# A change to a kernel

A Trainium2 kernel in raw Bass. Each change is traced through the code before it is run; then its result is given, and at the end why.

## The inputs

From the reference program:

~~~python
D_MODEL = 2048
BATCH = 1
SEQ = 256
DEPTH = 2
CHUNK = 64
N_A = DEPTH // 2
N_B = DEPTH - N_A
POOL_WINDOWS = (2, 4, 8, 16)
N_POOL_GROUPS = len(POOL_WINDOWS)
POOL_GC = D_MODEL // N_POOL_GROUPS
HEAD_DIM = 64
N_HEADS = D_MODEL // HEAD_DIM
KV_HEADS = N_HEADS // 8
GROUP = N_HEADS // KV_HEADS
WINDOW = 128
WIN_CHUNKS = WINDOW // CHUNK
ROT_DIM = HEAD_DIM // 4
ROPE_THETA = 500000.0
D_FF = ((8 * D_MODEL // 3 + 255) // 256) * 256
EPS = 1e-5
NEG = -1e30
kernel_name = "yoco_pool_swa_sink_hybrid"
_drawn_inputs = setup_inputs
def setup_inputs(seed: int = 0) -> dict:
    key = jax.random.key(seed)
    ks = jax.random.split(key, 16)
    f32 = jnp.float32
    D, F = D_MODEL, D_FF
    nrm = lambda k, shape, fan: jax.random.normal(k, shape, f32) * (fan ** -0.5)
    gain = lambda k, shape: 1.0 + 0.02 * jax.random.normal(k, shape, f32)
    return {
        "x": jax.random.normal(ks[0], (BATCH, SEQ, D), f32),
        "pool_norm": gain(ks[1], (N_A, D)),
        "pool_w": nrm(ks[2], (N_A, N_POOL_GROUPS, POOL_GC, POOL_GC), POOL_GC),
        "pool_b": 0.02 * jax.random.normal(ks[3], (N_A, N_POOL_GROUPS, POOL_GC), f32),
        "pool_scale": 0.5 + 0.1 * jax.random.normal(ks[4], (N_A, D), f32),
        "kv_norm": gain(ks[5], (D,)),
        "w_kv": nrm(ks[6], (D, 2 * KV_HEADS * HEAD_DIM), D),
        "attn_norm": gain(ks[7], (N_B, D)),
        "w_q": nrm(ks[8], (N_B, D, N_HEADS * HEAD_DIM), D),
        "sinks": jax.random.normal(ks[9], (N_B, N_HEADS), f32),
        "w_o": nrm(ks[10], (N_B, N_HEADS * HEAD_DIM, D), N_HEADS * HEAD_DIM),
        "ffn_norm": gain(ks[11], (DEPTH, D)),
        "w_gate": nrm(ks[12], (DEPTH, D, F), D),
        "w_up": nrm(ks[13], (DEPTH, D, F), D),
        "w_down": nrm(ks[14], (DEPTH, F, D), F),
        "final_norm": gain(ks[15], (D,)),
    }
def setup_inputs(seed=0):
    import zlib
    import numpy as np
    out = dict(_drawn_inputs(seed))
    spreads = {}
    factors = {'pool_norm': 5.41,
     'pool_b': 4.382,
     'kv_norm': 8.0,
     'attn_norm': 8.0,
     'sinks': 8.0,
     'ffn_norm': 2.925,
     'final_norm': 2.751}
    for name, (base, spread) in spreads.items():
        noise = np.random.default_rng([zlib.crc32(name.encode()), seed]).standard_normal(out[name].shape)
        drawn = base * np.exp(spread * noise) if base else spread * noise
        out[name] = __import__('jax').numpy.asarray(drawn.astype(out[name].dtype))
    for name, factor in factors.items():
        out[name] = (out[name] * factor).astype(out[name].dtype)
    return out
~~~

## The kernel

This version passes the check below. Parts that the changes do not touch are left out, as marked.

~~~python
from contextlib import ExitStack
from dataclasses import dataclass
import numpy as np
import concourse.bass as bass
from concourse import mybir
F32 = mybir.dt.float32
F32R = mybir.dt.float32r
ALU = mybir.AluOpType
ACT = mybir.ActivationFunctionType
AX_X = mybir.AxisListType.X
P = 128
D = 2048
S = 256
F = 5632
C = 512
T = S // P
KD = D // P
KF = F // P
NBLK = D // C
NFB = F // C
WINDOWS = (2, 4, 8, 16)
CHUNK = 64
NCH = S // CHUNK
# ... lines 24 to 32 left out
RING = 4
# ... lines 34 to 37 left out
    for k0, a, b in loads:
        out += [(k0, a, 0), (k0 + a, b, a * C)]
    return out
UNITS_D = units_of(LOADS_D)
UNITS_F = units_of(LOADS_F)
UD, UF = len(UNITS_D), len(UNITS_F)
SUM_TURNS = NFB - 2
SUM_UNITS = 19
FORMS = ("B11", "B21", "T1", "T2", "T3", "T4", "B22")
HALF = {"B11": (0, 0), "B21": (0, 2 * C), "T1": (1, 0), "T2": (1, 0), "T3": (0, 0), "T4": (0, 2 * C), "B22": (1, 2 * C)}
# ... lines 48 to 50 left out
class Load:
# ... lines 52 to 55 left out
    ready: int
    first: int
@dataclass
class Unit:
# ... lines 60 to 64 left out
    load: Load
    second: object
    off: int
    opens: tuple
    closes: tuple
class DownPlan:
    def __init__(self, sets, order):
        self.units, self.loads = [], []
        before = [-16 + 2 * (slot + 4) + 2 for slot in range(RING)]
# ... lines 74 to 99 left out
        for key in sorted(needs, key=lambda key: (needs[key][0], key[2])):
# ... lines 101 to 111 left out
            loads[key] = Load(slot, block, k, count[slot], before[slot], needs[key][0])
            self.loads.append(loads[key])
            before[slot] = 1 + max(n for n in needs[key]
                                   if kind == "own" or m == 0 and where[n][1] in ("B11", "B21", "T3", "T4")
                                   or m == 1 and where[n][1] not in ("B11", "B21"))
        self.loads.sort(key=lambda one: (one.ready, one.first, one.slot))
# ... lines 118 to 120 left out
        for n, (pair, form, n_set, m, k) in enumerate(where):
            if form == "own":
                dst = [(pair, m, t) for t in range(T)]
            else:
                dst = [(pair, {"B21": (0, 0), "T4": (0, 1), "B22": (1, 0)}.get(form, form))]
# ... lines 126 to 131 left out
        for n, (pair, form, n_set, m, k) in enumerate(where):
            if form == "own":
                load, second, off = loads[pair, "own", m, k // 4 * 4], None, k % 4 * C
            else:
                slot, off = HALF[form]
                load, second = loads[pair, "sum", slot, 4 * n_set], loads[pair, "sum", 1, 4 * n_set]
            self.units.append(Unit(pair, form, n_set, m, k, load, second, off,
                                   tuple(opened[d] == n for d in banks[n]), tuple(closed[d] == n for d in banks[n])))
        self.steps = (len(self.units) + RING - 1) // RING * RING
    def steps_of(self, n):
        return 1 if n + 1 < len(self.units) else self.steps - n
DOWN = [DownPlan(DOWN_SETS[l], DOWN_ORDER[l]) for l in range(2)]
@dataclass
class Lap:
# ... lines 146 to 150 left out
    def units(self, i=0):
        more = (SUM_UNITS - 16) * SUM_TURNS * self.layers + (DOWN[0].steps - 4 * UF) * self.downs
        return 8 * self.n + (more + i)
    def loads(self, slot):
        more = (-1 if slot < 2 else 1) * SUM_TURNS * self.layers + (DOWN[0].count[slot] - 4 * UF // 8) * self.downs
        return self.n + more
LAP_POOL = Lap(0, 0)
LAP_GU = [Lap(1, 0), Lap(44, 1, 1)]
LAP_GU_END = [Lap(21, 1), Lap(64, 2, 1)]
LAP_DOWN = [Lap(23, 1), Lap(66, 2, 1)]
# ... lines 161 to 168 stand in the diff
P1, P5, P6, P7 = 4, 5, 6, 7
JOB_GU = [4, 39]
JOB_DOWN = [26, 61]
JOB_KV = 30
JOB_Q = 31
# ... lines 174 to 187 left out
def trunk(nc, x, pool_w, pool_rows, pool_scale, w_kv, w_q, w_o, w_gate, w_up, w_down, final_norm,
# ... lines 189 to 198 left out
    with ExitStack() as ctx:
# ... lines 200 to 214 left out
        common = at("common", [P, T, C], F32, o_lo + 4 * (KF - 8) * S)
        s_lo = at("s_lo", [P, 4, 2, P], F32R, o_lo + 4 * (KF - 4) * S)
        s_f = at("s_f", [P, 4, 2, P], F32, o_lo + 4 * (KF - 4) * S)
# ... lines 218 to 220 left out
        raw, _ = place("raw", [P, RING, 4 * C], F32)
# ... lines 222 to 284 left out
        def sem(name):
            return ctx.enter_context(nc.semaphore(name))
        raw_in = [sem(f"raw_in{i}") for i in range(RING)]
        hi_ready = sem("hi_ready")
        unit_ready = sem("unit_ready")
# ... lines 290 to 293 left out
        t_free = [sem(f"t_free{b}") for b in range(2)]
        xt_full = sem("xt_full")
        xt_hi = sem("xt_hi")
        xt_lo = sem("xt_lo")
        quad_full = sem("quad_full")
# ... lines 299 to 304 stand in the diff
        d_sum = sem("d_sum")
        d_copied = sem("d_copied")
        pair_step = sem("pair_step")
        banks_free = sem("banks_free")
        p1_copied = sem("p1_copied")
        common_step = sem("common_step")
        gate_sum = sem("gate_sum")
        sums_free = sem("sums_free")
# ... lines 313 to 361 left out
        def turn_lap(l, j):
            return LAP_GU[l] if j == 0 else LAP_GU_END[l]
        def sum_units(l, j):
            return SUM_UNITS * j + ((LAP_GU[l] + 2).units() - SUM_UNITS)
# ... lines 366 to 386 left out
        def _(sp):
            for t in range(T):
                for half in range(2):
                    cols = slice(half * D // 2, (half + 1) * D // 2)
                    sp.dma_start(h[:, t, cols], x_v[:, t, cols]).then_inc(x_in[2 * t + half], 16)
# ... lines 392 to 399 stand in the diff
                sp.dma_start(raw[:, slot, 0:tiles * C].rearrange("p (k n) -> p k n", k=tiles),
                             w[:, k0:k0 + tiles, bass.ds(col, C)]).then_inc(raw_in[slot], 16)
# ... lines 402 to 408 stand in the diff
                                          (1, up_v[l], 0, -SUM_UNITS + AT["B22"] + 1),
                                          (2, gate_v[l], 1, -SUM_UNITS + AT["up", 5] + 1),
                                          (3, gate_v[l], 2, 0),
                                          (2, gate_v[l], 3, AT["gate", 3] + 1),
                                          (3, up_v[l], 1, AT["gate", 5] + 1),
                                          (2, up_v[l], 2, AT["gate", 7] + 1),
                                          (3, up_v[l], 3, AT["up", 3] + 1)):
                    sp.wait_ge(unit_ready, before + ready)
                    sp.dma_start(raw[:, slot, :].rearrange("p (k n) -> p k n", k=4),
                                 w[:, 4 * i:4 * i + 4, bass.ds(j * C, C)]).then_inc(raw_in[slot], 16)
            def load_down(l):
                for one in DOWN[l].loads:
                    sp.wait_ge(unit_ready, LAP_DOWN[l].units(one.ready))
                    sp.dma_start(raw[:, one.slot, :].rearrange("p (k n) -> p k n", k=4),
                                 down_v[l][:, one.k0:one.k0 + 4, one.block * C:(one.block + 1) * C]
                                 ).then_inc(raw_in[one.slot], 16)
            sp.dma_start(raw[:, 0, 0:2 * C].rearrange("p (k n) -> p k n", k=2),
                         pool_v[0][:, 0:2, :]).then_inc(raw_in[0], 16)
            sp.dma_start(band[:, 1:, :], bands[:, 1:, :]).then_inc(band_in, 16)
            sp.dma_start(raw[:, 0, 2 * C:4 * C].rearrange("p (k n) -> p k n", k=2),
                         pool_v[0][:, 2:4, :]).then_inc(half_in, 16)
            for g in range(1, NBLK):
                load(LAP_POOL, g, pool_v[g], 0, 4, 0)
# ... lines 432 to 437 left out
            with sp.Fori(1, NFB - 1) as j:
                load_sum_turn(0, j)
            load_gate_up(0, NFB - 1)
            load_down(0)
            for i, (k0, a, c) in enumerate(LOADS_D):
                load(LAP_KV, i, kv_v, k0, a + c, 0)
            with sp.Fori(0, GROUPS) as g:
                for i, (k0, a, c) in enumerate(LOADS_D):
                    load(LAP_Q + g, i, q_v, k0, a + c, g * C)
            for n in range(0, 16, 2):
                job, i = O_FIRST[n]
                load(LAP_O, n // 2, o_v, 2 * i, 4, job * C)
            with sp.Fori(2, NBLK) as b:
                for i, (k0, a, c) in enumerate(LOADS_D):
                    load(LAP_O + b, i, o_v, k0, a + c, b * C)
            load_gate_up(1, 0)
            with sp.Fori(1, NFB - 1) as j:
                load_sum_turn(1, j)
            load_gate_up(1, NFB - 1)
# ... lines 457 to 466 left out
        def _(ac):
            def round_hi(lap, i, tiles, off, gain=None, k0=0, shift=0):
                if i % 2 == 0:
                    ac.wait_ge(raw_in[(i // 2) % RING], 16 * (lap.loads((i // 2) % RING) + i // 8 + 1))
                used = lap.units(i - RING + 1 + shift)
                if not isinstance(used, int) or used > 0:
                    ac.wait_ge(unit_used, used)
                slot = raw[:, (i // 2) % RING, off:off + tiles * C]
# ... lines 475 to 504 left out
            def quad_move(l, j, n, quad=quad):
                if n == 0:
                    ac.wait_ge(quad_full, NFB * l + j + 1)
# ... lines 508 to 514 left out
            def act_hi(l, j):
                ac.wait_ge(at_full, NFB * l + j + 1)
# ... lines 517 to 541 left out
            def gate_out(l, j):
                job = JOB_GU[l] + 2 * j
                ac.wait_ge(unit_used, turn_lap(l, j).units(UD))
# ... lines 545 to 573 left out
                if i in (1, 5, 7):
                    mix_hi_part((i + 1) // 2 if i == 1 else (i - 1) // 2)
            turn_hi(FILL_POOL, xT_hi, 0, G_FFN0)
            squares(0, 0, 0, hblk)
            def sum_turn(l, j):
                before = sum_units(l, j)
# ... lines 580 to 593 stand in the diff
                        off = UNITS_D[unit[1]][2]
                        if unit == first_of:
                            ac.wait_ge(raw_in[slot], 16 * sum_loads(l, j, slot, nth))
                    nc.scalar.activation(w_hi[:, n % RING, :], raw[:, slot, off:off + 2 * C],
                                         ACT.Copy).then_inc(hi_ready, 1)
# ... lines 599 to 603 left out
                    if n == 10:
                        ac.wait_ge(job_out, 2 * j + JOB_GU[l])
                        nc.scalar.activation(common[:, 0, :], acc[:, P1, :], ACT.Copy).then_inc(p1_copied, 1)
                ac.wait_ge(gate_sum, SUM_TURNS * l + j)
# ... lines 608 to 610 left out
            def gate_up(l, j, first):
                lap = turn_lap(l, j)
                for i in range(2 * UD):
                    k0, tiles, off = UNITS_D[i % UD]
                    round_hi(lap, i, tiles, off, shift=1 if not first and i < SUM_UNITS % RING else 0)
# ... lines 616 to 634 left out
                    if first and i == 14:
                        ac.wait_ge(s_step, 5 * (l + 1))
                        nc.scalar.activation(s_hi[:, :, :, :], s_f[:, :, :, :], ACT.Copy).then_inc(s_rounded, 1)
            def down(l):
                plan, before = DOWN[l], LAP_DOWN[l].units()
                for n, unit in enumerate(plan.units):
                    ac.wait_ge(unit_used, before + n - RING + 1)
                    if n == unit.load.first or unit.form == "B22":
                        ac.wait_ge(raw_in[unit.load.slot], 16 * (LAP_DOWN[l].loads(unit.load.slot) + unit.load.nth))
                    if unit.form[0] == "T":
                        ac.wait_ge(d_sum, 4 * (sets_before(l, unit.pair) + unit.n_set) + int(unit.form[1]))
                    nc.scalar.activation(w_hi[:, n % RING, :], raw[:, unit.load.slot, unit.off:unit.off + 2 * C],
                                         ACT.Copy).then_inc(hi_ready, plan.steps_of(n))
                    if 3 <= n - UP_AT[l] < 11:
                        quad_move(l, NFB - 1, n - UP_AT[l] - 3, last_quad[l])
                    if n == UP_AT[l] + 11:
                        act_hi(l, NFB - 1)
# ... lines 652 to 656 left out
                    for p in range(2):
                        if n == plan.last_sum[p] + 3:
                            ac.wait_ge(unit_used, before + plan.last_sum[p] + 1)
                            if p == 0:
                                ac.wait_ge(at_full, NFB * (l + 1))
# ... lines 662 to 676 left out
            with ac.Fori(1, NFB - 1) as j:
                sum_turn(0, j)
            gate_up(0, NFB - 1, False)
            down(0)
            def exps(item):
# ... lines 682 to 685 left out
                if item >= 2:
                    before, half = (item - 2) // NCH, ((item - 2) % NCH) // 2
                    ac.wait_ge(t_full[e], FILL_G + FILL_Q * before + 1 + half + 1)
# ... lines 689 to 751 left out
            for g in range(GROUPS):
                for i, (k0, tiles, off) in enumerate(UNITS_D):
                    round_hi(LAP_Q + g, i, tiles, off, G_ATTN, k0)
                    if i == 2:
                        ac.wait_ge(unit_used, (LAP_Q + g).units())
# ... lines 757 to 775 left out
            for n, (job, i) in enumerate(O_FIRST):
                k0, tiles, off = UNITS_D[i]
                round_hi(LAP_O, n, tiles, (n % 2) * 2 * C)
                if n == 2:
                    ac.wait_ge(unit_used, LAP_O.units())
# ... lines 781 to 813 left out
        def _(ve):
            def split_lo(lap, i, tiles, off, gain=None, k0=0):
                ve.wait_ge(hi_ready, lap.units(i + 1))
                slot = raw[:, (i // 2) % RING, off:off + tiles * C]
                if gain is None:
                    nc.vector.tensor_tensor(w_lo[:, i % RING, 0:tiles * C], slot,
                                            w_hi[:, i % RING, 0:tiles * C].bitcast(F32),
                                            ALU.subtract).then_inc(unit_ready, 1)
# ... lines 822 to 827 left out
                last.then_inc(unit_ready, 1)
            def lo_of(dst, hi, src, gain, k):
                return nc.vector.scalar_tensor_tensor(out=dst[:, k, :], in0=src, scalar=gains[:, gain, k:k + 1],
                                                      in1=hi[:, k, :].bitcast(F32), op0=ALU.mult,
                                                      op1=ALU.subtract)
            def turn_lo(fill_hi, dst, hi, k, gain=None):
                for b in range(2):
                    ve.wait_ge(t_hi[b], fill_hi + 1)
                    if gain is None:
                        last = nc.vector.tensor_tensor(
                            dst[:, bass.ds(k + 2 * b, 2), :],
                            acc[:, TURN + b, :].rearrange("p (a s) -> p a s", a=2),
                            hi[:, bass.ds(k + 2 * b, 2), :].bitcast(F32), ALU.subtract)
# ... lines 841 to 850 left out
            def pool_out(g):
# ... lines 852 to 858 left out
                for t in range(T):
                    ve.wait_ge(ysc_done, 2 * g + t + 1)
                    last = nc.vector.tensor_tensor(hblk[:, t, :], ysc[:, t, :], h[:, t, g * C:(g + 1) * C],
                                                   ALU.add)
# ... lines 863 to 879 left out
            def x_lo_part(l, c, gain=None):
                ve.wait_ge(xt_hi, TURNED * l + c + 1)
                if gain is None:
                    last = nc.vector.tensor_tensor(xT_lo[:, 4 * c:4 * c + 4, :], xT_f[:, 4 * c:4 * c + 4, :],
                                                   xT_hi[:, 4 * c:4 * c + 4, :].bitcast(F32), ALU.subtract)
# ... lines 885 to 888 left out
            def residual_out(pair, c, used):
                ve.wait_ge(unit_used, used)
                for t in range(T):
                    last = nc.vector.tensor_tensor(h[:, t, c * C:(c + 1) * C], pair_bank(pair, t),
                                                   h[:, t, c * C:(c + 1) * C], ALU.add)
# ... lines 894 to 900 left out
            def up_out(l, j):
                job = JOB_GU[l] + 2 * j + 1
                pair = (JOB_GU[l] + 1) % 2
                ve.wait_ge(unit_used, turn_lap(l, j).units(2 * UD))
# ... lines 905 to 913 left out
            nc.vector.tensor_tensor(vec_r[32:32 + NBLK, :], vecs[:, :], vec_r[0:NBLK, :].bitcast(F32),
                                    ALU.subtract).then_inc(vec_lo, 1)
# ... lines 916 to 959 left out
            def act_lo(l, j):
                ve.wait_ge(at_hi, NFB * l + j + 1)
                nc.vector.tensor_tensor(hT_lo[:, 4 * j:4 * j + 4, :], hT_f[:, 4 * j:4 * j + 4, :],
                                        hT_hi[:, 4 * j:4 * j + 4, :].bitcast(F32), ALU.subtract).then_inc(at_lo, 1)
            def act_sums(l):
                xa = xsum.rearrange("p (h k) (t s) -> p h k t s", h=2, t=T)
                a11, a12, a21, a22 = (xa[:, h, :, t, :] for t in range(T) for h in range(2))
# ... lines 967 to 978 stand in the diff
                                        ALU.subtract).then_inc(sums_free, 1)
            def sum_turn(l, j):
# ... lines 981 to 990 stand in the diff
                        src = raw[:, LOADED[unit[0], unit[1] // 2 * 2][0], off:off + 2 * C]
                    nc.vector.tensor_tensor(w_lo[:, n % RING, :], src, w_hi[:, n % RING, :].bitcast(F32),
# ... lines 993 to 1000 stand in the diff
                        common_out(l, j - 1)
                    elif n == 3:
# ... lines 1003 to 1019 stand in the diff
                        ve.wait_ge(unit_used, before + AT["gate", 7] + 1)
# ... lines 1021 to 1045 stand in the diff
                up = (JOB_GU[l] + 1) % 2
                nc.vector.tensor_tensor(common[:, :, :], acc[:, 2 * up:2 * up + 2, :], common[:, :, :],
                                        ALU.add).then_inc(common_step, 1)
            def common_out(l, j):
                ve.wait_ge(common_step, 4 * (SUM_TURNS * l + j))
                ve.wait_ge(job_out, JOB_GU[l] + 2 * j + 1)
                for t in range(T):
                    last = nc.vector.scalar_tensor_tensor(out=act[:, t, :], in0=common[:, t, :],
# ... lines 1054 to 1056 left out
            def gate_up(l, j, first):
                lap = turn_lap(l, j)
                for i in range(2 * UD):
                    k0, tiles, off = UNITS_D[i % UD]
                    split_lo(lap, i, tiles, off)
# ... lines 1062 to 1070 left out
                    if first and l == 1:
                        if i == 2:
                            residual_out((JOB_O + 3) % 2, 3, LAP_GU[1].units())
# ... lines 1074 to 1091 left out
            def down_sums(l, m):
                c = max(DOWN_SETS[0]) * l + m
                xa = d_x[l][m].rearrange("p (h k) (t s) -> p h k t s", h=2, t=T)
                a11, a12, a21, a22 = (xa[:, h, :, t, :] for t in range(T) for h in range(2))
                f = d_f[l][m]
                if l == 1 and m == 3:
                    ve.wait_ge(at_full, NFB * (l + 1))
                if m == 0:
                    ve.wait_ge(at_lo, NFB * l + max(DOWN_SETS[l]))
                    ve.wait_ge(unit_used, LAP_DOWN[l].units())
                else:
                    ve.wait_ge(d_step, 5 * c)
                nc.vector.tensor_tensor(d_x[l][m][:, :, :], hT_hi[:, 4 * m:4 * m + 4, :].bitcast(F32),
                                        hT_lo[:, 4 * m:4 * m + 4, :].bitcast(F32), ALU.add).then_inc(d_step, 1)
                ve.wait_ge(d_step, 5 * c + 1)
                nc.vector.tensor_tensor(f[:, 0, :, :], a21, a22, ALU.add).then_inc(d_step, 1)
                nc.vector.tensor_tensor(f[:, 2, :, :], a11, a21, ALU.subtract).then_inc(d_step, 1)
                ve.wait_ge(d_step, 5 * c + 2)
                nc.vector.tensor_tensor(f[:, 1, :, :], f[:, 0, :, :], a11, ALU.subtract).then_inc(d_step, 1)
                ve.wait_ge(d_step, 5 * c + 4)
                nc.vector.tensor_tensor(f[:, 3, :, :], a12, f[:, 1, :, :], ALU.subtract).then_inc(d_step, 1)
            def down_sums_lo(l, m):
                ve.wait_ge(d_rounded, max(DOWN_SETS[0]) * l + m + 1)
                nc.vector.tensor_tensor(d_lo[l][m][:, :, :, :], d_f[l][m][:, :, :, :], d_hi[l][m][:, :, :, :].bitcast(F32),
                                        ALU.subtract).then_inc(d_ready, 1)
            def pair_common(l, p, step):
# ... lines 1118 to 1123 left out
                if step == 0:
                    ve.wait_ge(unit_used, LAP_DOWN[l].units(DOWN[l].last_sum[p] + 1))
                    nc.vector.tensor_tensor(h[:, 0, first], acc[:, P1, :], h[:, 0, first], ALU.add).then_inc(pair_step, 1)
                    ve.wait_ge(d_copied, 2 * l + p + 1)
                    nc.vector.tensor_tensor(hblk[:, 0, :], acc[:, P6, :], hblk[:, 0, :], ALU.add).then_inc(pair_step, 1)
                if step == 1:
                    ve.wait_ge(pair_step, c + 2)
                    nc.vector.tensor_tensor(hblk[:, 1, :], acc[:, P7, :], hblk[:, 0, :], ALU.add).then_inc(pair_step, 1)
                    ve.wait_ge(pair_step, c + 3)
                    nc.vector.tensor_tensor(h[:, 1, first], hblk[:, 1, :], h[:, 1, first], ALU.add).then_inc(pair_step, 1)
                if step == 2:
                    ve.wait_ge(pair_step, c + 4)
                    nc.vector.tensor_tensor(hblk[:, :, :], acc[:, P5:P5 + 1, :].to_broadcast([P, T, C]), hblk[:, :, :],
                                            ALU.add).then_inc(banks_free, 1)
                if step == 3:
                    ve.wait_ge(banks_free, 2 * l + p + 1)
                    nc.vector.tensor_tensor(h[:, :, second], hblk[:, :, :], h[:, :, second],
                                            ALU.add).then_inc(pair_step, 4)
            def down_out(l, b):
                used = LAP_DOWN[l].units(DOWN[l].block_end[b // 2][b % 2] + 1)
# ... lines 1144 to 1153 left out
            def down(l):
                plan, before = DOWN[l], LAP_DOWN[l].units()
                due = {}
                for n, unit in enumerate(plan.units):
                    ve.wait_ge(hi_ready, before + n + 1)
                    src = raw[:, unit.load.slot, unit.off:unit.off + 2 * C]
                    nc.vector.tensor_tensor(w_lo[:, n % RING, :], src, w_hi[:, n % RING, :].bitcast(F32),
                                            ALU.subtract).then_inc(unit_ready, plan.steps_of(n))
                    halves = {name: raw[:, slot, off:off + 2 * C] for name, (slot, off) in HALF.items()}
                    if unit.form != "own":
                        c = 4 * (sets_before(l, unit.pair) + unit.n_set)
                    if unit.form == "B11":
                        ve.wait_ge(raw_in[1], 16 * (LAP_DOWN[l].loads(1) + unit.second.nth))
                        nc.vector.tensor_tensor(halves["T1"], halves["T1"], halves["B11"],
                                                ALU.subtract).then_inc(d_sum, 1)
                    if unit.form == "T1":
                        ve.wait_ge(d_sum, c + 1)
                        nc.vector.tensor_tensor(halves["T2"], halves["B22"], halves["T1"],
                                                ALU.subtract).then_inc(d_sum, 1)
                        due[n + 1], due[n + 2] = ("T3", c), ("T4", c)
                    if n in due:
                        form, c = due[n]
                        ve.wait_ge(d_sum, c + 2)
                        if form == "T3":
                            nc.vector.tensor_tensor(halves["T3"], halves["T2"], halves["B11"],
                                                    ALU.subtract).then_inc(d_sum, 1)
                        else:
                            nc.vector.tensor_tensor(halves["T4"], halves["B21"], halves["T2"],
                                                    ALU.subtract).then_inc(d_sum, 1)
# ... lines 1183 to 1210 left out
            def row_stats(item):
# ... lines 1212 to 1222 left out
                nc.vector.tensor_tensor(sinkd[:, e, :], sink[:, heads], nmax[:, e, :],
                                        ALU.add).then_inc(sinkd_ready, 1)
            def normalise(item):
# ... lines 1226 to 1229 left out
                nc.vector.tensor_tensor(den[:, e, :], rsum[:, e, :], esink[:, e, :], ALU.add).then_inc(den_step, 1)
# ... lines 1231 to 1245 left out
            def o_lo_part(g, half):
                for e in range(2):
# ... lines 1248 to 1250 left out
                    nc.vector.tensor_tensor(oT_lo[:, PAIRS * g:PAIRS * (g + 1), cols],
                                            acc[:, WORK + e, 0:PAIRS * CHUNK].rearrange("p (a s) -> p a s", a=PAIRS),
                                            oT_hi[:, PAIRS * g:PAIRS * (g + 1), cols].bitcast(F32),
                                            ALU.subtract).then_inc(v_free[e], 1)
# ... lines 1255 to 1303 left out
            for n, (job, i) in enumerate(O_FIRST):
                k0, tiles, off = UNITS_D[i]
# ... lines 1306 to 1337 left out
            def finish(t, parts, done):
                for n, (cols, bank, used) in enumerate(parts):
# ... lines 1340 to 1342 left out
                    nc.vector.tensor_tensor(hblk[:, t, wide], bank, rest, ALU.add).then_inc(last_step, 1)
# ... lines 1344 to 1370 left out
        def _(te):
            def product(lap, i, at_hi, at_lo, k0, tiles, pair, first, last_unit, tokens=range(T), item=None):
                te.wait_ge(unit_ready, lap.units(i + 1))
# ... lines 1374 to 1453 left out
            def sum_turn(l, j):
                before = sum_units(l, j)
                gate, up = JOB_GU[l] % 2, (JOB_GU[l] + 1) % 2
                first_tok, second_tok = slice(0, P), slice(P, S)
                def sum_product(n, dst, hi, lo, start, stop):
                    te.wait_ge(unit_ready, before + n + 1)
# ... lines 1460 to 1470 left out
                for n, unit in enumerate(SUM_ORDER):
                    if unit == "B11":
                        te.wait_ge(sums_free, j + (SUM_TURNS + 1) * l)
# ... lines 1474 to 1486 left out
                    else:
                        m, u = unit
                        if u == 2:
                            te.wait_ge(job_out, 2 * j + (JOB_GU[l] + (0 if m == "up" else -1)))
                        te.wait_ge(unit_ready, before + n + 1)
# ... lines 1492 to 1504 left out
            def gate_up(l, j, first):
                lap = turn_lap(l, j)
# ... lines 1507 to 1521 left out
            def down(l):
                plan, before = DOWN[l], LAP_DOWN[l].units()
                te.wait_ge(at_lo, NFB * l + NFB - 1)
                asked = set()
                for n, unit in enumerate(plan.units):
# ... lines 1527 to 1537 left out
                    if unit.form == "own":
                        if unit.k0 + 2 > KF - 4:
                            te.wait_ge(at_lo, NFB * (l + 1))
# ... lines 1541 to 1548 left out
                    if unit.form == "B11" and unit.n_set == 0:
                        if p == 0:
                            te.wait_ge(sums_free, (SUM_TURNS + 1) * (l + 1))
# ... lines 1552 to 1555 left out
                    te.wait_ge(unit_ready, before + n + 1)
# ... lines 1557 to 1571 left out
            def down_product(l, n, unit, tokens):
                te.wait_ge(unit_ready, LAP_DOWN[l].units(n + 1))
# ... lines 1574 to 1607 left out
            def scores(g, half, swap):
# ... lines 1609 to 1619 left out
                for a in range(2):
                    for e in range(2):
# ... lines 1622 to 1626 left out
                        col = (2 * par + a) * P
                        last = nc.tensor.matmul(acc[:, WORK + e, col:col + keys],
# ... lines 1629 to 1708 left out
            with te.Fori(1, NFB - 1) as j:
                sum_turn(1, j)
            gate_up(1, NFB - 1, False)
            down(1)
            units = DOWN[1].units
            ends = range(len(units) - RING, len(units))
            for n in ends:
                last = down_product(1, n, units[n], [0])
            last.then_inc(tile0_done, 1)
            tok = slice((T - 1) * P, T * P)
            for part in range(2):
                dst = (pair_bank((JOB_DOWN[1] + NBLK - 1) % 2, T - 1)[:, 0:C // 2], acc[:, TURN, 0:C // 2])[part]
                for n in ends:
                    for kk in range(2):
                        k = units[n].k0 + kk
# ... lines 1724 to 1734 left out
        def _(gp):
            nc.gpsimd.memset(ident[:, :], 0.0).then_inc(ident_ready, 1)
            gp.wait_ge(ident_ready, 1)
# ... lines 1738 to 1740 left out
            for n, row in enumerate((0, 32)):
                gp.wait_ge(ident_ready, 3 + n)
# ... lines 1743 to 1745 left out
            for piece in x_in:
                gp.wait_ge(piece, 16)
            gp.wait_ge(small_in, 32)
            nc.gpsimd.tensor_scalar(nsink[:, :], sink[:, :], -1.0, None, ALU.mult).then_inc(ident_ready, 1)
            def store(job, c):
                gp.wait_ge(job_out, job + 1)
                nc.gpsimd.tensor_copy(h[:, :, bass.ds(c * C, C)], hblk[:, :, :]).then_inc(h_stored, 1)
# ... lines 1753 to 1758 stand in the diff
                    zt = z[:, t, 0:heads * DH].rearrange("p (h d) -> p h d", h=heads)
                    cos = ropes[:, 0, t, :].unsqueeze(1).to_broadcast([P, heads, ROT])
                    sin = ropes[:, 1, t, :].unsqueeze(1).to_broadcast([P, heads, ROT])
                    a, b = rope_a[:, t, 0:heads, :], rope_b[:, t, 0:heads, :]
                    nc.gpsimd.tensor_tensor(a, zt[:, :, 0:ROT], cos, ALU.mult)
                    nc.gpsimd.tensor_tensor(b[:, :, 0:half], zt[:, :, half:ROT], sin[:, :, 0:half], ALU.mult)
                    last = nc.gpsimd.tensor_tensor(b[:, :, half:], zt[:, :, 0:half], sin[:, :, half:], ALU.mult)
                last.then_inc(rope_step, 1)
                gp.wait_ge(rope_step, n + 1)
                for t in range(T):
                    zt = z[:, t, 0:heads * DH].rearrange("p (h d) -> p h d", h=heads)
# ... lines 1770 to 1780 stand in the diff
        for t in range(P):
            for s in range(t, t + w):
                m[t, g, s] = np.float32(1) / np.float32(min(s + 1, w))
                if s < P:
                    m[t, g, BANDW + s] = np.float32(1) / np.float32(w)
# ... lines 1786 to 1795 left out
def kernel(x, pool_norm, pool_w, pool_b, pool_scale, kv_norm, w_kv, attn_norm, w_q, sinks, w_o,
# ... lines 1797 to 1811 left out
    arrays = {n + "_in": np.ascontiguousarray(a) for n, a in arrays.items()}
    nc = bacc.Bacc("TRN2", target_bir_lowering=False, num_devices=1)
    args = {n[:-3]: nc.dram_tensor(n, a.shape, mybir.dt.from_np(a.dtype), kind="ExternalInput").ap()
            for n, a in arrays.items()}
# ... lines 1816 to 1820 left out
~~~

## The check

Each version is built for the chip and then run in the instruction-level simulator with its race detector on. The run must end, and the outputs must be finite and agree with the reference within bounds. A version can fail by a data race, a semaphore race, a deadlock, NaN or inf, wrong values, a read of memory that it has not written, or a refusal by the build. The simulator fills memory that was never written with NaN and refuses most reads of bytes that still belong to an earlier tile.

## Change 1, to the kernel above

~~~diff
--- before.py
+++ after.py
@@ -161,8 +161,9 @@
 LAP_KV = Lap(35, 1, 1)
 LAP_Q = Lap(36, 1, 1)
 LAP_O = Lap(40, 1, 1)
-SUM_ORDER = ["B11", ("gate", 2), ("gate", 3), "B21", ("gate", 4), "T1", ("gate", 5), ("gate", 6), ("gate", 7), "T2",
-             ("up", 2), "T3", "T4", ("up", 3), "B22", ("up", 4), ("up", 5), ("up", 6), ("up", 7)]
+TURN_HALF = {"B11": (0, 0), "B21": (0, 2 * C), "T1": (0, 0), "T2": (0, 0), "T3": (1, 0), "T4": (0, 2 * C), "B22": (1, 2 * C)}
+SUM_ORDER = ["B11", ("gate", 2), ("gate", 3), "B21", ("gate", 4), "T1", ("gate", 5), ("gate", 6), "T3", ("gate", 7), "T2",
+             ("up", 2), ("up", 3), "T4", "B22", ("up", 4), ("up", 5), ("up", 6), ("up", 7)]
 AT = {u: n for n, u in enumerate(SUM_ORDER)}
 LOADED = {("gate", 2): (2, 1), ("gate", 4): (3, 1), ("gate", 6): (2, 2),
           ("up", 2): (3, 2), ("up", 4): (2, 3), ("up", 6): (3, 3)}
@@ -299,6 +300,8 @@
         s_step = sem("s_step")
         s_rounded = sem("s_rounded")
         t_sum = sem("t_sum")
+        t2_in = sem("t2_in")
+        t4_in = sem("t4_in")
         d_step = sem("d_step")
         d_rounded = sem("d_rounded")
         d_ready = sem("d_ready")
@@ -392,8 +395,8 @@
                 if t == 0:
                     sp.dma_start(band[:, 0:1, :], bands[:, 0:1, :]).then_inc(band0_in, 16)
             sp.dma_start(gains[:, :, :], gain_cols).then_inc(gains_in, 16)
-            def load(lap, i, w, k0, tiles, col):
-                ready = lap.units(2 * i - 2 * RING + 2)
+            def load(lap, i, w, k0, tiles, col, late=0):
+                ready = lap.units(2 * i - 2 * RING + 2 + late)
                 if not isinstance(ready, int) or ready > 0:
                     sp.wait_ge(unit_ready, ready)
                 slot = i % RING
@@ -402,7 +405,8 @@
             def load_gate_up(l, j):
                 for m, w in enumerate((gate_v[l], up_v[l])):
                     for i, (k0, a, b) in enumerate(LOADS_D):
-                        load(turn_lap(l, j), 4 * m + i, w, k0, a + b, j * C)
+                        late = 1 if j > 0 and m == i == 0 else 0
+                        load(turn_lap(l, j), 4 * m + i, w, k0, a + b, j * C, late)
             def load_sum_turn(l, j):
                 before = sum_units(l, j)
                 for slot, w, i, ready in ((0, gate_v[l], 0, -SUM_UNITS + AT["T4"] + 1),
@@ -580,14 +584,18 @@
                 for n, unit in enumerate(SUM_ORDER):
                     done = {0: -2, 1: -1, 2: 0, 3: 0}.get(n, n - RING + 1)
                     ac.wait_ge(unit_used, before + done)
-                    if unit in HALF:
-                        slot, off = HALF[unit]
+                    if unit in TURN_HALF:
+                        slot, off = TURN_HALF[unit]
                         if unit == "B11":
                             ac.wait_ge(raw_in[0], 16 * sum_loads(l, j, 0, 1))
                         elif unit == "B22":
                             ac.wait_ge(raw_in[1], 16 * sum_loads(l, j, 1, 1))
-                        elif unit != "B21":
-                            ac.wait_ge(t_sum, 4 * j + (4 * SUM_TURNS * l - 4 + int(unit[1])))
+                        elif unit in ("T1", "T3"):
+                            ac.wait_ge(t_sum, 2 * j + (2 * SUM_TURNS * l - 2 + (1 if unit == "T1" else 2)))
+                        elif unit == "T2":
+                            ac.wait_ge(t2_in, 16 * j + 16 * SUM_TURNS * l)
+                        elif unit == "T4":
+                            ac.wait_ge(t4_in, 16 * j + 16 * SUM_TURNS * l)
                     else:
                         first_of = (unit[0], unit[1] // 2 * 2)
                         slot, nth = LOADED[first_of]
@@ -967,12 +975,12 @@
                 nc.vector.tensor_tensor(xsum[:, :, :], xT_hi[:, 0:4, :].bitcast(F32), xT_lo[:, 0:4, :].bitcast(F32),
                                         ALU.add).then_inc(s_step, 1)
                 ve.wait_ge(s_step, 5 * l + 1)
-                nc.vector.tensor_tensor(s_f[:, 0, :, :], a21, a22, ALU.add).then_inc(s_step, 1)
+                nc.vector.tensor_tensor(s_f[:, 0, :, :], a21, a22, ALU.subtract).then_inc(s_step, 1)
                 nc.vector.tensor_tensor(s_f[:, 2, :, :], a11, a21, ALU.subtract).then_inc(s_step, 1)
                 ve.wait_ge(s_step, 5 * l + 2)
                 nc.vector.tensor_tensor(s_f[:, 1, :, :], s_f[:, 0, :, :], a11, ALU.subtract).then_inc(s_step, 1)
                 ve.wait_ge(s_step, 5 * l + 4)
-                nc.vector.tensor_tensor(s_f[:, 3, :, :], a12, s_f[:, 1, :, :], ALU.subtract).then_inc(s_step, 1)
+                nc.vector.tensor_tensor(s_f[:, 3, :, :], a12, s_f[:, 1, :, :], ALU.add).then_inc(s_step, 1)
             def act_sums_lo(l):
                 ve.wait_ge(s_rounded, l + 1)
                 nc.vector.tensor_tensor(s_lo[:, :, :, :], s_f[:, :, :, :], s_hi[:, :, :, :].bitcast(F32),
@@ -981,10 +989,10 @@
                 before = sum_units(l, j)
                 c = SUM_TURNS * l + j - 1
                 gate, up = JOB_GU[l] % 2, (JOB_GU[l] + 1) % 2
-                halves = {name: raw[:, slot, off:off + 2 * C] for name, (slot, off) in HALF.items()}
+                halves = {name: raw[:, slot, off:off + 2 * C] for name, (slot, off) in TURN_HALF.items()}
                 for n, unit in enumerate(SUM_ORDER):
                     ve.wait_ge(hi_ready, before + n + 1)
-                    if unit in HALF:
+                    if unit in TURN_HALF:
                         src = halves[unit]
                     else:
                         off = UNITS_D[unit[1]][2]
@@ -993,8 +1001,12 @@
                                             ALU.subtract).then_inc(unit_ready, 1)
                     if n == 0:
                         ve.wait_ge(raw_in[1], 16 * sum_loads(l, j, 1, 1))
-                        nc.vector.tensor_tensor(halves["T1"], halves["T1"], halves["B11"],
-                                                ALU.subtract).then_inc(t_sum, 1)
+                        nc.vector.tensor_tensor(halves["T1"], halves["B11"], halves["T3"],
+                                                ALU.add).then_inc(t_sum, 1)
+                    if n == 2:
+                        ve.wait_ge(t_sum, 2 * c + 1)
+                        nc.vector.tensor_tensor(halves["T3"], halves["T3"], halves["B22"],
+                                                ALU.add).then_inc(t_sum, 1)
                     if n == 1 and j > 1:
                         common_up(l, j - 1)
                     if n == 3 and j > 1:
@@ -1003,17 +1015,6 @@
                         up_out(l, j - 1)
                     if n in (4, 5):
                         quad_turn(l, j - 1, n - 4)
-                    if n == 7:
-                        ve.wait_ge(t_sum, 4 * c + 1)
-                        nc.vector.tensor_tensor(halves["T2"], halves["B22"], halves["T1"],
-                                                ALU.subtract).then_inc(t_sum, 1)
-                    if n == 8:
-                        ve.wait_ge(t_sum, 4 * c + 2)
-                        nc.vector.tensor_tensor(halves["T3"], halves["T2"], halves["B11"],
-                                                ALU.subtract).then_inc(t_sum, 1)
-                    if n == 9:
-                        nc.vector.tensor_tensor(halves["T4"], halves["B21"], halves["T2"],
-                                                ALU.subtract).then_inc(t_sum, 1)
                     if n == 14:
                         act_lo(l, j - 1)
                     if n == 12:
@@ -1021,25 +1022,25 @@
                         ve.wait_ge(p1_copied, c + 1)
                         nc.vector.tensor_tensor(act[:, 0, :], pair_bank(gate, 0), common[:, 0, :],
                                                 ALU.add).then_inc(common_step, 1)
-                    if n == 13:
+                    if n == 15:
                         ve.wait_ge(unit_used, before + AT["T2"] + 1)
                         ve.wait_ge(common_step, 4 * c + 1)
                         nc.vector.tensor_tensor(common[:, 0, :], acc[:, P6, :], common[:, 0, :],
                                                 ALU.add).then_inc(common_step, 1)
-                    if n == 15:
+                    if n == 16:
                         ve.wait_ge(unit_used, before + AT["T3"] + 1)
                         ve.wait_ge(common_step, 4 * c + 2)
                         nc.vector.tensor_tensor(common[:, 1, :], acc[:, P7, :], common[:, 0, :],
                                                 ALU.add).then_inc(common_step, 1)
-                    if n == 16:
+                    if n == 17:
                         ve.wait_ge(unit_used, before + AT["T4"] + 1)
                         ve.wait_ge(common_step, 4 * c + 3)
                         nc.vector.tensor_tensor(act[:, 1, :], pair_bank(gate, 1), common[:, 1, :],
                                                 ALU.add).then_inc(gate_sum, 1)
-                    if n == 17:
+                    if n == 18:
                         ve.wait_ge(gate_sum, c + 1)
                         nc.vector.tensor_tensor(common[:, :, :], acc[:, P5:P5 + 1, :].to_broadcast([P, T, C]),
-                                                common[:, :, :], ALU.add).then_inc(sums_free, 1)
+                                                common[:, :, :], ALU.subtract).then_inc(sums_free, 1)
             def common_up(l, j):
                 ve.wait_ge(unit_used, sum_units(l, j + 1))
                 ve.wait_ge(sums_free, (SUM_TURNS + 1) * l + j + 1)
@@ -1753,6 +1754,16 @@
             for g in range(NBLK):
                 gp.wait_ge(mix_full, 2 * g + 2)
                 store(g, g)
+            def turn_sums(l):
+                halves = {name: raw[:, slot, off:off + 2 * C] for name, (slot, off) in TURN_HALF.items()}
+                for j in range(1, NFB - 1):
+                    before, c = sum_units(l, j), SUM_TURNS * l + j - 1
+                    gp.wait_ge(t_sum, 2 * c + 1)
+                    gp.wait_ge(unit_ready, before + AT["T1"] + 1)
+                    gp.dma_start(halves["T2"], halves["B22"], accum_op=ALU.add).then_inc(t2_in, 16)
+                    gp.wait_ge(unit_ready, before + AT["B21"] + 1)
+                    gp.wait_ge(t2_in, 16 * (c + 1))
+                    gp.dma_start(halves["T4"], halves["T2"], accum_op=ALU.add).then_inc(t4_in, 16)
             def rotate(z, heads, n):
                 half = ROT // 2
                 for t in range(T):
@@ -1770,11 +1781,13 @@
                     last = nc.gpsimd.tensor_tensor(zt[:, :, 0:ROT], rope_a[:, t, 0:heads, :],
                                                    rope_b[:, t, 0:heads, :], ALU.add)
                 return last
+            turn_sums(0)
             gp.wait_ge(job_out, JOB_KV + 1)
             rotate(k_dup, HPG, 0).then_inc(kv_ready, 1)
             for g in range(GROUPS):
                 gp.wait_ge(job_out, JOB_Q + g + 1)
                 rotate(q, HPG, g + 1).then_inc(q_ready, 1)
+            turn_sums(1)
 def band_matrices():
     m = np.zeros((P, len(WINDOWS), BANDW + P), np.float32)
     for g, w in enumerate(WINDOWS):
~~~

### Trace

1. Hunks in order.
   - `TURN_HALF` is new: T1 and T2 at raw slot 0 low, T3 at slot 1 low, T4 at slot 0 high. `SUM_ORDER` is permuted: B11 0, g2 1, g3 2, B21 3, g4 4, T1 5, g5 6, g6 7, T3 8, g7 9, T2 10, u2 11, u3 12, T4 13, B22 14, u4..u7 15..18.
   - Semaphores `t2_in` and `t4_in` are added.
   - SP `load` gains `late`, set for the first load of the last `gate_up`.
   - ACT's waits change for T1, T3 (`t_sum`, two per turn), T2 and T4 (the new semaphores).
   - `act_sums` has two sign changes in `s_f`.
   - DVE makes T1 at n==0 and T3 at n==2; the sums at 7, 8, 9 are gone; the combining steps move to n 15..18, with one ADD turned to subtract.
   - gpsimd gets `turn_sums`, two accumulating DMAs per turn, called for l=0 before KV and for l=1 at the end.

2. Algebra. Slot 0 holds gate rows 0-3 (B11 low, B21 high) and slot 1 holds up rows 0-3 (B12 low, B22 high). Before: T1=B12-B11, T2=B22-B12+B11, T3=B22-B12, T4=B21-T2. Now T1=B11+B12, T3=B12+B22, T2=T1+B22, T4=B21+T2. Do these match the new S values?
   Negate a12, a22, b21, b22 (the product is unchanged), then negate the up column. The old formulas become T1'=-(B11+B12), T2'=B11+B12+B22, T3'=B12+B22, T4'=-(B21+T2'); S1'=a21-a22, S2'=S1'-a11, S3'=a11-a21, S4'=-(a12+S2').
   The new code has exactly `a21, a22, ALU.subtract` and `a12, s_f[:, 1], ALU.add`. So P5 and P3 come out negated, P6 and P7 unchanged, and a22·T4 equals (-a22)·T4'.

3. Outputs under those signs. Gate token 0 is P1 plus its bank; gate token 1 is P1+P6+P7+a22·T4, still added. Up of token 0 in the transformed problem is U+P5'+P3', and the real up is its negative: P5new-U+P3new; token 1 is the same without P3. The code has P5 as in0 and `common` as in1 with `ALU.subtract`, and then `common_up` adds the up bank holding P3new. Signs agree. `down_sums` and `down` keep their own formulas, `down` with `HALF`, which still exists. Which bank each T goes to lies in left-out TE lines; the consumers still read P5, P6, P7 for T1, T2, T3 by name.

4. T1 in place. At n==0 DVE has waited `hi_ready` before+1, so ACT has read B11. Its own lo subtract reads B11 just before T1 reads the same half and overwrites it in place. B12 is covered by the `raw_in[1]` wait. Is B11 needed later? T3 no longer uses it. At n==2 T3 waits `2 * c + 1`, then overwrites B12, whose only other reader, T1, is finished. ACT waits 2j+2·SUM_TURNS·l-1 = 2c+1 for T1 and 2c+2 for T3. With j=1, l=0: 1 and 2; j=9: 17 and 18; l=1, j=1: 19 and 20. These match DVE's two increments per turn.

5. First accumulating DMA: destination slot 0 low, source B22. The Trainium skill says accumulation during DMA belongs to GpSimd, and that nothing may touch the destination bytes meanwhile. Last readers of T1 are ACT's hi and DVE's lo at unit 5; `gp.wait_ge(unit_ready, before + AT["T1"] + 1)` closes both, since lo follows hi. T1's write is before `t_sum` 2c+1. B22 was loaded before T1 was made, by the `raw_in[1]` wait; DVE only reads B22. Next reader of the destination: ACT at T2 waiting 16j+16·SUM_TURNS·l = 16(c+1), all 16 increments of each DMA. DVE's lo follows through `hi_ready`.

6. Second DMA: destination slot 0 high (B21), source slot 0 low (T2). Waits: unit_ready B21+1 (both B21 readers finished) and `t2_in` 16(c+1), so the first accumulate has landed, as the skill requires of a dependent DMA. ACT and DVE may read T2 at the same time, read against read. ACT's T4 waits `t4_in` 16(c+1).
   Can increments of two turns mix on one semaphore? The next T2 DMA waits for unit 5 of the next turn, far after this one's completion. The next T4 DMA waits for the next turn's B21; DVE reached that after this turn's T4, which ACT began only after `t4_in`. They do not mix.

7. Reuse of slots by SP. Slot 0's reload waits -19+AT T4+1 = -5 in the next turn: T4's lo done, hence `t4_in`, hence both DMAs complete. Slot 1 waits -4: B22 (14) done, T3 (8) and the DMA read earlier. Slot 2 waits -2: u5 is 16, good.
   First turn after `gate_up(l,0)` of 16 units: slot 0's last units 8, 9 end at -6, so -5 covers; slot 1 ends at -4, slot 2 at -2, each met.
   Inside a turn: the slot 3 reload for u2 waits g5+1=7 after g4, g5; slot 2 for u4 waits 10 after g6, g7; slot 3 for u6 waits u3+1=13. All cover the two readers.
   Last `gate_up`: i=0 would wait -6, before T4 at 13; `late` makes it -5. i=1 waits -4 and i=2 waits -2, i=3 waits 0. For l=1 the same offsets hold.

8. Deadlock question. ACT at n=10 waits for gp, which needs only unit 5 ready; at n=13 it needs units 3 and `t2_in`. DVE reaches these without the T2 result. DVE n==12 waits g7 used (10 units), n==15 waits T2 used (11), n==16 T3 (9), n==17 T4 (14): each unit is already split by then. The gp queue: pool stores first, then `turn_sums(0)`, then KV and Q, then `turn_sums(1)`, matching program phases; KV waits `JOB_KV`, which comes after down(0).

9. Combining chain. `common_step` goes 4c+1 at 12, 4c+2 at 15, 4c+3 at 16, 4c+4 in `common_up`; `gate_sum` at 17, `sums_free` at 18. TE's next B11 waits `sums_free`, so P5..P7 are not rewritten early. ACT's wait on `gate_sum` follows its loop, and DVE needs no more from it by then.

10. Legality. Operands are F32 SBUF with 128 partitions in dim 0 and 1024 contiguous elements, no cast, so the accumulate form is within the skill's limits. Two semaphores and no SBUF are added; the total of semaphores is in left-out lines.

11. No fault is found. The riskiest new access is the accumulate into slot 0 low over T1, closed by the `unit_ready` wait for T1 and the `t2_in` wait before ACT's T2. Remaining doubt is in the left-out TE lines that use the order. Forecast: the version passes.

Verdict before the run: it passes the check (chance of passing: 87 in 100).

### Result

The version passed the check. It also gave the right result on a Trainium2 chip.

## Why change 1 passed

A near version failed with a data race:

~~~text
RaceCondition: Single-core race (core 0)
WRITE(raw_62) without proper synchronization with prior op READ(raw_62) that updates t4_in to 144, but this WRITE only waited on t4_in >= 128. Both are SDMA packets (numbered per (queue, engine) ring, over the whole run, in the order their producers registered them): prior is packets on SWDGE queue 0 (qPoolDynamic) engines 0,1,2,3,4,5,6,7,8,9,10,11,12,13,14,15 (#17 on engine 0); current is packets on HWDGE queue of SP (qSPDynamicHW) engines 0,1,2,3,4,5,6,7,8,9,10,11,12,13,14,15 (#95 on engine 0): different DMA queues, and nothing but a waited semaphore orders packets across queues. Remedy: wai [cut]
[cut]
~~~

From that version to this one:

~~~diff
--- before.py
+++ after.py
@@ -396,6 +396,6 @@
                     sp.dma_start(band[:, 0:1, :], bands[:, 0:1, :]).then_inc(band0_in, 16)
             sp.dma_start(gains[:, :, :], gain_cols).then_inc(gains_in, 16)
-            def load(lap, i, w, k0, tiles, col):
-                ready = lap.units(2 * i - 2 * RING + 2)
+            def load(lap, i, w, k0, tiles, col, late=0):
+                ready = lap.units(2 * i - 2 * RING + 2 + late)
                 if not isinstance(ready, int) or ready > 0:
                     sp.wait_ge(unit_ready, ready)
@@ -406,5 +406,6 @@
                 for m, w in enumerate((gate_v[l], up_v[l])):
                     for i, (k0, a, b) in enumerate(LOADS_D):
-                        load(turn_lap(l, j), 4 * m + i, w, k0, a + b, j * C)
+                        late = 1 if j > 0 and m == i == 0 else 0
+                        load(turn_lap(l, j), 4 * m + i, w, k0, a + b, j * C, late)
             def load_sum_turn(l, j):
                 before = sum_units(l, j)
~~~

The weakest place was the end of the last sum turn, where SP reloads slot 0 for the closing `gate_up`. The T4 accumulate reads T2 in slot 0 low and updates B21 in slot 0 high. SP's only link to its completion is ACT's wait on `t4_in` at T4, passed on through `hi_ready` and DVE's `unit_ready`.

A turn has 19 units and T4 is unit 13, so it is finished at the lap start minus 5. `2 * i - 2 * RING + 2` gives -6 for i=0, which covers only units up to ("up", 3) at 12. In the old order T4 was unit 12, so the same -6 was enough.

`late = 1 if j > 0 and m == i == 0 else 0` makes it -5. The near version lacks it. Its message fits layer 0's ninth turn: the read updates `t4_in` to 144 = 16·9, while SP's write was ordered only after 128, the eighth turn's value. The message names `raw` and the two queues; the repair changes only the wait of this slot 0 load, so the write is this load. Inside the sum turns the reload already waits `-SUM_UNITS + AT["T4"] + 1`, also -5.

The rule is in the message and the Trainium skill: only a waited completion semaphore orders DMAs across queues.

The trace in hindsight. The forecast was right. Step 7 decided it: it counted "i=0 would wait -6, before T4 at 13; late makes it -5", which is exactly the near version's race. Step 6 supplied the link, with ACT's T4 waiting for `t4_in` at 16(c+1), 144 in the ninth turn.



Step 11 ranked the accumulate over T1 as the riskiest access, while the run that failed broke at the slot 0 reload that step 7 had closed. Steps 3 and 11 leaned on left-out TE lines for the banks and the order of use, and step 10 left the semaphore total open. The pass in the simulator and the right result on the chip settle those doubts for this version.

To carry over. When a DMA newly reads or updates a ring slot and the order of units moves, recount every reload of that slot, the one in the following lap with its own wait formula included, and check that its count covers the unit whose wait proves the DMA complete.
